# A change to a kernel

A Trainium2 kernel in Tile for eight cores. Each change is traced through the code before it is run; then its result is given, and at the end why.

## The inputs

From the reference program:

~~~python
D_MODEL = 2048
BATCH = 1
SEQ = 512
DEPTH = 1
CHUNK = 64
D_MIX = D_MODEL
D_LRU = D_MIX // 2
D_POOL = D_MIX - D_LRU
LRU_HEADS = 16
LRU_HEAD_DIM = D_LRU // LRU_HEADS
CONV_WIDTH = 4
LRU_C = 8.0
POOL_WINDOWS = (2, 4, 8, 16)
POOL_GROUPS = len(POOL_WINDOWS)
POOL_GROUP_DIM = D_POOL // POOL_GROUPS
D_FF = ((8 * D_MODEL + 3 * 256 - 1) // (3 * 256)) * 256
N_MOD = 6
EPS = 1e-6
kernel_name = "hybrid_rglru_pool_swiglu_adaln"
_drawn_inputs = setup_float32
def setup_float32(seed: int = 0) -> dict:
    key = jax.random.key(0)
    ks = jax.random.split(key, 24)
    f32 = jnp.float32
    nrm = lambda k, shape, s: jax.random.normal(k, shape, f32) * s
    a0 = jax.random.uniform(ks[12], (DEPTH, D_LRU), f32, 0.9, 0.999)
    s0 = a0 ** (1.0 / LRU_C)
    lam = jnp.log(s0) - jnp.log1p(-s0)
    return {
        "x": nrm(ks[0], (BATCH, SEQ, D_MODEL), 1.0),
        "c": nrm(ks[1], (BATCH, D_MODEL), 1.0),
        "w_ada": nrm(ks[2], (DEPTH, D_MODEL, N_MOD * D_MODEL), 0.5 * D_MODEL ** -0.5),
        "b_ada": nrm(ks[3], (DEPTH, N_MOD * D_MODEL), 0.02),
        "g_norm_mix": 1.0 + nrm(ks[4], (DEPTH, D_MODEL), 0.05),
        "w_in": nrm(ks[5], (DEPTH, D_MODEL, 2 * D_LRU + D_POOL), D_MODEL ** -0.5),
        "w_conv": nrm(ks[6], (DEPTH, CONV_WIDTH, D_LRU), CONV_WIDTH ** -0.5),
        "b_conv": nrm(ks[7], (DEPTH, D_LRU), 0.02),
        "w_rg_a": nrm(ks[8], (DEPTH, LRU_HEADS, LRU_HEAD_DIM, LRU_HEAD_DIM), LRU_HEAD_DIM ** -0.5),
        "b_rg_a": nrm(ks[9], (DEPTH, D_LRU), 0.02),
        "w_rg_i": nrm(ks[10], (DEPTH, LRU_HEADS, LRU_HEAD_DIM, LRU_HEAD_DIM), LRU_HEAD_DIM ** -0.5),
        "b_rg_i": nrm(ks[11], (DEPTH, D_LRU), 0.02),
        "lru_lambda": lam,
        "w_pool": nrm(ks[13], (DEPTH, POOL_GROUPS, POOL_GROUP_DIM, POOL_GROUP_DIM), POOL_GROUP_DIM ** -0.5),
        "ls_pool": 1.0 + nrm(ks[14], (DEPTH, POOL_GROUPS, POOL_GROUP_DIM), 0.1),
        "w_out": nrm(ks[15], (DEPTH, D_MIX, D_MODEL), D_MIX ** -0.5),
        "g_norm_ffn": 1.0 + nrm(ks[16], (DEPTH, D_MODEL), 0.05),
        "w_ffn_gate": nrm(ks[17], (DEPTH, D_MODEL, D_FF), D_MODEL ** -0.5),
        "w_ffn_up": nrm(ks[18], (DEPTH, D_MODEL, D_FF), D_MODEL ** -0.5),
        "w_ffn_down": nrm(ks[19], (DEPTH, D_FF, D_MODEL), D_FF ** -0.5),
        "g_norm_final": 1.0 + nrm(ks[20], (D_MODEL,), 0.05),
    }
def setup_float32(seed=0):
    import zlib
    import numpy as np
    out = dict(_drawn_inputs(seed))
    spreads = {}
    factors = {'g_norm_mix': 3.609,
     'b_conv': 4.122,
     'b_rg_a': 25.373,
     'b_rg_i': 8.0,
     'ls_pool': 2.951,
     'g_norm_ffn': 3.991}
    for name, (base, spread) in spreads.items():
        noise = np.random.default_rng([zlib.crc32(name.encode()), seed]).standard_normal(out[name].shape)
        drawn = base * np.exp(spread * noise) if base else spread * noise
        out[name] = __import__('jax').numpy.asarray(drawn.astype(out[name].dtype))
    for name, factor in factors.items():
        out[name] = (out[name] * factor).astype(out[name].dtype)
    return out
def setup_inputs():
    return {k: jnp.asarray(v).astype(jnp.bfloat16) for k, v in setup_float32(0).items()}
~~~

## The kernel

This version passes the check below.

~~~python
import ml_dtypes
import numpy as np
import concourse.bass as bass
from concourse import mybir
CORES = ("core_a", "core_b", "hbm")
F = mybir.ActivationFunctionType
A = mybir.AluOpType
BF = mybir.dt.bfloat16
F32 = mybir.dt.float32
EPS = 1e-6
def input_shard_spec():
    last = (None, CORES)
    return {
        "g_norm_mix": last,
        "g_norm_ffn": last,
        "w_conv": (None, None, CORES),
        "b_conv": last,
        "b_rg_a": last,
        "b_rg_i": last,
        "lru_lambda": last,
        "w_rg_a": (None, CORES, None, None),
        "w_rg_i": (None, CORES, None, None),
        "w_out": (None, None, CORES),
        "w_ffn_gate": (None, None, CORES),
        "w_ffn_up": (None, None, CORES),
        "w_ffn_down": (None, None, CORES),
        "g_norm_final": (CORES,),
    }
def pool_bands():
    out = np.zeros((8, 128, 272), np.float32)
    s = np.arange(128)[:, None]
    t = np.arange(128)[None, :]
    for r in range(8):
        w = 2 ** (r // 2 + 1)
        inside = (s <= t) & (s > t - w)
        out[r, :, 0:128] = inside / np.minimum(t + 1, w) - (s == t)
        out[r, :, 128:256] = inside / w - (s == t)
        t2 = np.arange(16)[None, :] + 128
        out[r, :, 256:272] = (s > t2 - w) / w
    return out.astype(ml_dtypes.bfloat16)
def kernel(tc, ins, outs):
    nc = tc.nc
    out = outs[0][0]
    T = 256
    K = 1024
    band_dram = nc.inline_tensor(pool_bands(), name="pool_bands")
    ident_dram = nc.inline_tensor(np.eye(128).astype(ml_dtypes.bfloat16), name="ident128")
    dve, act, pe, pool, sp = nc.vector, nc.scalar, nc.tensor, nc.gpsimd, nc.sync
    E = mybir.EngineType
    X = mybir.AxisListType.X
    with tc.sbuf_pool(name="keep", bufs=1) as keep, \
         tc.sbuf_pool(name="r1", bufs=1) as r1, \
         tc.sbuf_pool(name="r2", bufs=1) as r2p, \
         tc.sbuf_pool(name="r3", bufs=1) as r3, \
         tc.sbuf_pool(name="r4", bufs=1) as r4, \
         tc.psum_pool(name="ps", bufs=8) as psp, \
         tc.manual_schedule(engines={E.PE, E.Activation, E.DVE, E.Pool, E.SP}):
        def ps_tile(dtype=F32):
            return psp.tile([128, 512 if dtype == F32 else 1024], dtype, tag="ps", name="ps")
        def kt(shape, dtype, name, bufs=None):
            return keep.tile(shape, dtype, name=name, tag=name, bufs=bufs)
        place = {"xrb": 40 * K, "hst": 40 * K + 2112}
        at = 40 * K + 2112 + 2048
        for n, b in (("xc", 1024), ("gr", 1024), ("gl", 1024), ("tr", 1024), ("ti", 1024), ("a", 1024), ("tn", 1024), ("xcb", 512), ("x1", 1024), ("sq2", 512), ("x1b2", 512)):
            place[n] = at
            at += 2 * b
        place["xn"] = place["tr"]
        def et(shape, dtype, name, bufs=None):
            if name in place:
                return r2p.tile(shape, dtype, name=name, tag=name, bufs=bufs, offset=place[name])
            return kt(shape, dtype, name, bufs)
        st1g = kt([128, 8, 4], F32, "st1g")
        s2g = kt([128, 8, 2], F32, "s2g")
        hg = [r1.tile([128, 8, 2, T], BF, name=f"hg{c}", offset=8 * K * c) for c in range(2)]
        yg = [r2p.tile([128, 8, 2, T], BF, name=f"yg{c}", offset=8 * K * c) for c in range(2)]
        sg = [kt([128, 8, 2], F32, f"sg{c}") for c in range(2)]
        zg = [kt([128, 8, 2, T], BF, f"zg{c}") for c in range(2)]
        def meet(shared, n):
            return tc.collective(replica_groups=[list(range(8))], shared_outs=[t[:] for t in shared], sems=n)
        AG3 = "R p f -> S p R f"
        AG4 = "R p j f -> S p R j f"
        first = meet([st1g, s2g, *hg, *yg, *sg, *zg], 10)
        cc = first.__enter__()
        sems = list(cc.sems)
        def gather(dst, src, pat):
            s = sems.pop(0)
            cc.remote_dma_broadcast_einops(dst[:], src[:], remote_sem=s, repeat=pat)
            cc.wait_inc(s, 16, acquire=[dst[:]])
        DEPTH = 3
        queued = []
        sync_dep = mybir.DependencyInfo(mybir.DependencyClass.Sync, mybir.DependencyReason.DATA)
        def load(o, i):
            d = sp.dma_start(out=o, in_=i)
            if len(queued) >= DEPTH:
                tc.add_manual_dep(d.ins, queued[-DEPTH].ins.name, sync_dep, reason="queue depth")
            queued.append(d)
        wo = r4.tile([128, 16, 256], BF, name="wo", offset=0)
        wov = ins["w_out"][0].rearrange("(k p) m -> p k m", p=128)
        def load_wo(k):
            load(wo[:, k:k + 4, :], wov[:, k:k + 4, :])
        crow = kt([16, 128], BF, "crow")
        prow = kt([20, 128], BF, "prow")
        ident = kt([128, 128], BF, "ident")
        wpl = r3.tile([128, 8, 256], BF, name="wpl", offset=0)
        wplv = ins["w_pool"][0].rearrange("g (h c) d -> c (g h) d", c=128)
        act.dma_start(out=crow[:], in_=ins["c"][0].rearrange("(j p) -> j p", p=128))
        act.dma_start(out=ident[:], in_=ident_dram[:, :])
        act.dma_start(out=wpl[:, 0:4], in_=wplv[:, 0:4])
        pool.dma_start(out=prow[0:4, :], in_=ins["w_conv"][0])
        for i, n in enumerate(("b_conv", "b_rg_a", "b_rg_i", "lru_lambda")):
            (pool if i % 2 else act).dma_start(out=prow[4 + i:5 + i, :], in_=ins[n][:, :])
        act.dma_start(out=prow[8:10, :], in_=ins["g_norm_mix"][0].rearrange("(j p) -> j p", p=128))
        act.dma_start(out=prow[10:12, :], in_=ins["g_norm_ffn"][0].rearrange("(j p) -> j p", p=128))
        pool.dma_start(out=prow[12:20, :], in_=ins["ls_pool"][0].rearrange("g (j p) -> (g j) p", p=128))
        pid = sp.partition_id()
        xs = kt([128, 4, 256], BF, "xs")
        load(xs[:], ins["x"][0].rearrange("(t p) (r m) -> p t r m", p=128, r=8)[:, :, bass.ds(pid, 1), :].rearrange("p t r m -> p t (r m)"))
        badar = kt([6, 256], BF, "badar")
        bview = ins["b_ada"][0].rearrange("(t r m) -> t r m", t=6, r=8)
        sp.dma_start(out=badar[:], in_=bview[:, bass.ds(pid, 1), :].rearrange("t r m -> t (r m)"))
        aview = ins["w_ada"][0].rearrange("(k p) (t r m) -> p k t r m", p=128, t=6, r=8)
        def load_ada(t):
            if t == 5:
                w = kt([128, 16, 256], BF, "ada5")
            else:
                w = r2p.tile([128, 16, 256], BF, name="ada", tag="ada", bufs=3, offset=16 * K)
            for k in range(0, 16, 4):
                load(w[:, k:k + 4, :], aview[:, k:k + 4, t, bass.ds(pid, 1), :].rearrange("p k r m -> p k (r m)"))
            return w
        ada = {1: load_ada(1), 0: load_ada(0)}
        win = [r1.tile([128, 16, 128], BF, name=f"win{c}", offset=16 * K + 4 * K * c) for c in range(3)]
        wiv = ins["w_in"][0].rearrange("(k p) (c r m) -> p k c r m", p=128, c=3, r=8)
        def load_win(c):
            for k in range(0, 16, 4):
                load(win[c][:, k:k + 4, :], wiv[:, k:k + 4, c, bass.ds(pid, 1), :].rearrange("p k r m -> p k (r m)"))
        load_win(0)
        wra = kt([128, 128], BF, "wra")
        wri = kt([128, 128], BF, "wri")
        pool.memset(wra[:], 0.0)
        pool.memset(wri[:], 0.0)
        for h in range(2):
            q = slice(64 * h, 64 * h + 64)
            sp.dma_start(out=wra[q, q], in_=ins["w_rg_a"][0, h])
            sp.dma_start(out=wri[q, q], in_=ins["w_rg_i"][0, h])
        load_win(1)
        band = kt([128, 272], BF, "band")
        sp.dma_start(out=band[:], in_=band_dram[bass.ds(pid, 1), :, :].rearrange("r p t -> p (r t)"))
        load_win(2)
        load_wo(8)
        load_wo(12)
        load(wpl[:, 4:8], wplv[:, 4:8])
        ada[2] = load_ada(2)
        load_wo(0)
        load_wo(4)
        ada[4] = load_ada(4)
        ada[3] = load_ada(3)
        bgt2 = kt([1, 256], BF, "bgt2")
        sp.dma_start(out=bgt2[:], in_=bview[5:6, bass.ds(pid, 1), :].rearrange("t r m -> t (r m)"))
        gfr = kt([1, 256], BF, "gfr")
        sp.dma_start(out=gfr[:], in_=ins["g_norm_final"][:].rearrange("(o m) -> o m", o=1))
        guv = [ins[n][0].rearrange("(k p) f -> p k f", p=128) for n in ("w_ffn_gate", "w_ffn_up")]
        gu = []
        for k in range(0, 16, 2):
            g = r1.tile([128, 2, 1408], BF, name=f"gu{k}", offset=2816 * (14 - k))
            load(g[:, :, 0:704], guv[0][:, k:k + 2, :])
            load(g[:, :, 704:1408], guv[1][:, k:k + 2, :])
            gu += [g[:, 0, :], g[:, 1, :]]
        ada[5] = load_ada(5)
        dn = kt([128, 8, 5, 256], BF, "dn")
        dnh = kt([64, 8, 256], BF, "dnh")
        dv = ins["w_ffn_down"][0].rearrange("(r f) d -> r f d", r=8)
        load(dnh[:], dv[:, 640:704].rearrange("r p d -> p r d"))
        for r in range(8):
            load(dn[:, r], dv[r, 0:640].rearrange("(j p) d -> p j d", p=128))
        ones = kt([128, 128], BF, "ones")
        epst = kt([128, 1], F32, "epst")
        xrb = et([128, 515], F32, "xrb")
        dve.memset(epst[:], EPS)
        dve.memset(ones[:], 1.0)
        dve.memset(xrb[:, 0:3], 0.0)
        warm = kt([128, 1], F32, "warm")
        act.activation(warm[:], epst[:], F.Tanh)
        pt = ps_tile(BF)
        pe.transpose(pt[:, 0:16], crow[:, :], ident[0:16, 0:16])
        pcc = kt([128, 16], F32, "pcc")
        dve.tensor_copy(pcc[:], pt[:, 0:16])
        cth = kt([128, 16], F32, "c_th")
        cact = kt([128, 16], BF, "cact")
        act.activation(cth[:], pcc[:], F.Tanh, scale=0.5)
        dve.scalar_tensor_tensor(cth[:], cth[:], 1.0, pcc[:], op0=A.add, op1=A.mult)
        dve.tensor_scalar(cact[:], cth[:], 0.5, None, op0=A.mult)
        pt = ps_tile(BF)
        for j in range(2):
            pe.transpose(pt[:, 6 * j:6 * j + 6], badar[:, 128 * j:128 * j + 128], ident[0:6, 0:6])
        bada = kt([128, 2, 6], F32, "bada")
        dve.tensor_copy(bada[:].rearrange("p j t -> p (j t)"), pt[:, 0:12])
        pt = ps_tile(BF)
        pe.transpose(pt[:, 0:20], prow[:, :], ident[0:20, 0:20])
        pc = kt([128, 20], F32, "pc")
        dve.tensor_copy(pc[:], pt[:, 0:20])
        wcv = [pc[:, i:i + 1] for i in range(4)]
        bconv, lam = pc[:, 4:5], pc[:, 7:8]
        sm = kt([128, 16], F32, "sm")
        ab, e, w1, d, eq, ls, s4, n4, ha, hi = [sm[:, i:i + 1] for i in range(10)]
        dve.scalar_tensor_tensor(ab, lam, -1.0, lam, op0=A.mult, op1=A.min)
        ssq = kt([128, 4], F32, "ssq")
        junk = kt([128, 256], BF, "junk", bufs=2)
        act.activation(e, ab, F.Exp)
        act.activation(w1, e, F.Ln, bias=1.0)
        for t in range(4):
            dve.scalar_tensor_tensor(junk[:], xs[:, t, :], 1.0, xs[:, t, :], op0=A.mult, op1=A.mult, accum_out=ssq[:, t:t + 1])
        gather(st1g, ssq, AG3)
        xsT = kt([128, 2, 512], BF, "xsT")
        for j in range(2):
            p = ps_tile(BF)
            for t in range(4):
                pe.transpose(p[:, 128 * t:128 * t + 128], xs[:, t, 128 * j:128 * j + 128], ident[:])
            act.activation(xsT[:, j, :], p[:, 0:512], F.Copy)
        def rstd_rows(stat, n):
            r = kt([128, 4], F32, "rrow", bufs=3)
            dve.tensor_reduce(r[:, 0:n], stat[:].rearrange("p r t -> p t r"), axis=X, op=A.add)
            act.activation(r[:, 0:n], r[:, 0:n], F.Sqrt, scale=1.0 / 2048, bias=epst[:])
            dve.reciprocal(r[:, 0:n], r[:, 0:n])
            p = ps_tile()
            for i in range(n):
                g = kt([128, 128], BF, "diag", bufs=4)
                dve.tensor_scalar(g[:], ident[:], r[:, i:i + 1], None, op0=A.mult)
                pe.matmul(p[:, 128 * i:128 * i + 128], ones[:], g[:], start=True, stop=True)
            return p
        mod = kt([128, 2, 6], F32, "mod")
        gs1 = kt([128, 2], F32, "gs1")
        xn = et([128, 2, 512], F32, "xn")
        hb = [kt([128, 2, T], BF, f"hb{c}") for c in range(2)]
        def ada_cols(t):
            p = ps_tile()
            for k4 in range(0, 16, 4):
                for j in range(2):
                    for k in range(k4, k4 + 4):
                        pe.matmul(p[:, j:j + 1], ada[t][:, k, 128 * j:128 * j + 128], cact[:, k:k + 1], start=k == 0 and j == 0, stop=k == 15 and j == 1)
            dve.tensor_tensor(mod[:, :, t], p[:, 0:2], bada[:, :, t], op=A.add)
        def warm_pe(n):
            p = ps_tile()
            for i in range(n):
                pe.matmul(p[:, 0:256], ones[:], xsT[:, 0, 0:256], start=True, stop=True)
        def norm_in(c):
            for j in range(2):
                dve.tensor_tensor(xn[:, j, T * c:T * c + T], xsT[:, j, T * c:T * c + T], rows[:, T * c:T * c + T], op=A.mult)
        def modulate_in(c):
            for j in range(2):
                dve.tensor_scalar(hb[c][:, j, :], xn[:, j, T * c:T * c + T], gs1[:, j:j + 1], mod[:, j, 0:1], op0=A.mult, op1=A.add)
            gather(hg[c], hb[c], AG4)
        ada_cols(1)
        dve.scalar_tensor_tensor(gs1[:], mod[:, :, 1], 1.0, pc[:, 8:10], op0=A.add, op1=A.mult)
        dve.tensor_scalar(d, e, 1.0, -1.0, op0=A.add, op1=A.add)
        dve.tensor_scalar(eq, d, 0.0, None, op0=A.is_equal)
        dve.tensor_tensor(d, d, eq, op=A.add)
        dve.reciprocal(d, d)
        dve.tensor_tensor(w1, w1, d, op=A.mult)
        dve.tensor_tensor(w1, w1, eq, op=A.add)
        dve.tensor_tensor(w1, w1, e, op=A.mult)
        dve.tensor_scalar(ls, lam, 0.0, None, op0=A.min)
        dve.tensor_tensor(ls, ls, w1, op=A.subtract)
        dve.tensor_scalar(s4, ls, 4.0, None, op0=A.mult)
        dve.tensor_scalar(n4, ls, -4.0, None, op0=A.mult)
        dve.tensor_scalar(ha, pc[:, 5:6], 0.5, None, op0=A.mult)
        dve.tensor_scalar(hi, pc[:, 6:7], 0.5, None, op0=A.mult)
        rows = rstd_rows(st1g, 4)
        act.activation(warm[:], epst[:], F.Tanh)
        norm_in(0)
        ada_cols(0)
        modulate_in(0)
        norm_in(1)
        warm_pe(16)
        hst = et([128, 512], F32, "hst")
        xpt = kt([128, 4, 128], BF, "xpt")
        yt = [kt([128, 2, T], BF, f"yt{c}") for c in range(2)]
        def ft(n, dt=F32):
            return et([128, T], dt, n, bufs=2)
        def hk(c, k):
            return hg[c][:, k // 2, k % 2, :]
        def mix(c):
            lo = 3 + T * c
            pr, pg = ps_tile(), ps_tile()
            for k in range(16):
                pe.matmul(pr[:, 0:T], win[0][:, k, :], hk(c, k), start=k == 0, stop=k == 15)
            act.activation(xrb[:, lo:lo + T], pr[:, 0:T], F.Copy)
            xc, xcb = ft("xc"), ft("xcb", BF)
            act.activation(xc[:], pr[:, 0:T], F.Identity, scale=wcv[3], bias=bconv)
            for i in (2, 1, 0):
                dve.scalar_tensor_tensor(xc[:], xrb[:, lo - 3 + i:lo - 3 + i + T], wcv[i], xc[:], op0=A.mult, op1=A.add)
            dve.tensor_copy(xcb[:], xc[:])
            if c == 0:
                modulate_in(1)
            for k in range(16):
                pe.matmul(pg[:, 0:T], win[1][:, k, :], hk(c, k), start=k == 0, stop=k == 15)
            q = ps_tile()
            pe.matmul(q[:, 0:T], wra[:], xcb[:], start=True, stop=True)
            pe.matmul(q[:, T:2 * T], wri[:], xcb[:], start=True, stop=True)
            tr, ti, a, tn, gr, gl = [ft(n) for n in ("tr", "ti", "a", "tn", "gr", "gl")]
            act.activation(gr[:], pg[:, 0:T], F.Copy)
            act.activation(gl[:], gr[:], F.Square)
            pool.tensor_scalar(gl[:], gl[:], 0.044715 * 0.7978845608028654, 0.7978845608028654, op0=A.mult, op1=A.add)
            pool.tensor_tensor(gl[:], gl[:], gr[:], op=A.mult)
            act.activation(tr[:], q[:, 0:T], F.Tanh, scale=0.5, bias=ha)
            act.activation(a[:], tr[:], F.Exp, scale=s4, bias=s4)
            act.activation(tn[:], tr[:], F.Tanh, scale=n4, bias=n4)
            act.activation(ti[:], q[:, T:2 * T], F.Tanh, scale=0.5, bias=hi)
            act.activation(gl[:], gl[:], F.Tanh)
            dve.tensor_tensor(tr[:], a[:], a[:], op=A.mult)
            dve.scalar_tensor_tensor(tn[:], tr[:], 1.0, tn[:], op0=A.add, op1=A.mult)
            dve.scalar_tensor_tensor(ti[:], ti[:], 1.0, xc[:], op0=A.add, op1=A.mult)
            act.activation(tn[:], tn[:], F.Sqrt, scale=0.25)
            if c:
                fold_pool()
            for t in (2 * c, 2 * c + 1):
                p = ps_tile()
                for k in range(16):
                    pe.matmul(p[:, 0:128], hk(c, k)[:, 128 * (t % 2):128 * (t % 2) + 128], win[2][:, k, :], start=k == 0, stop=k == 15)
                act.activation(xpt[:, t, :], p[:, 0:128], F.Copy)
            dve.scalar_tensor_tensor(gl[:], gl[:], 1.0, gr[:], op0=A.add, op1=A.mult)
            dve.tensor_tensor(ti[:], ti[:], tn[:], op=A.mult)
            init = 0.0 if c == 0 else hst[:, T - 1:T]
            dve.tensor_tensor_scan(hst[:, T * c:T * c + T], a[:], ti[:], init, A.mult, A.add)
            dve.scalar_tensor_tensor(yt[c][:, 0, :], hst[:, T * c:T * c + T], 0.5, gl[:], op0=A.mult, op1=A.mult)
            p = ps_tile()
            for t in (2 * c, 2 * c + 1):
                b0 = 0 if t == 0 else 128
                o = 128 * (t % 2)
                pe.matmul(p[:, o:o + 128], xpt[:, t, :], band[:, b0:b0 + 128], start=True, stop=t == 0)
                if t:
                    pe.matmul(p[:, o:o + 16], xpt[:, t - 1, :], band[:, 256:272], start=False, stop=True)
            dve.tensor_copy(yt[c][:, 1, :], p[:, 0:T])
            gather(yg[c], yt[c], AG4)
            if c == 0:
                act.activation(warm[:], epst[:], F.Tanh)
        wpT = r3.tile([128, 4, 2, 256], BF, name="wpT", offset=4 * K)
        w2 = kt([128, 8, 256], BF, "w2")
        def fold_pool():
            for g in range(4):
                p = ps_tile(BF)
                for dt in range(2):
                    for h in range(2):
                        pe.transpose(p[:, 256 * dt + 128 * h:256 * dt + 128 * h + 128], wpl[:, 2 * g + h, 128 * dt:128 * dt + 128], ident[:])
                for dt in range(2):
                    dve.tensor_scalar(wpT[:, g, dt, :], p[:, 256 * dt:256 * dt + 256], pc[:, 12 + 2 * g + dt:13 + 2 * g + dt], None, op0=A.mult)
            for g in range(4):
                p = ps_tile()
                for h in range(2):
                    for dt in range(2):
                        pe.matmul(p[:, 256 * h:256 * h + 256], wpT[:, g, dt, 128 * h:128 * h + 128], wo[:, 8 + 2 * g + dt, :], start=dt == 0, stop=dt == 1)
                act.activation(w2[:, 2 * g:2 * g + 2, :].rearrange("p h m -> p (h m)"), p[:, 0:512], F.Copy)
        mix(0)
        mix(1)
        x1k = kt([128, 4, 256], BF, "x1k")
        gs2 = kt([128, 2], F32, "gs2")
        sh2 = kt([128, 2], F32, "sh2")
        def out_matmuls(c):
            p = ps_tile()
            for half, w in ((1, w2), (0, wo)):
                for j in range(2):
                    for r in range(8):
                        pe.matmul(p[:, T * j:T * j + T], w[:, r, 128 * j:128 * j + 128], yg[c][:, r, half, :], start=half == 1 and j == 0 and r == 0, stop=half == 0 and j == 1 and r == 7)
            return p
        def out_stats(c, p):
            x1 = []
            st = kt([128, 2], F32, f"st{c}")
            s = et([128, 2, T], BF, "sq2", bufs=1)
            for j in range(2):
                x = et([128, T], F32, "x1", bufs=2)
                dve.scalar_tensor_tensor(x[:], p[:, T * j:T * j + T], mod[:, j, 2:3], xsT[:, j, T * c:T * c + T], op0=A.mult, op1=A.add)
                act.activation(s[:, j, :], x[:], F.Square)
                x1.append(x)
            p = ps_tile()
            for i in range(2):
                for j in range(2):
                    pe.matmul(p[:, i:i + 1], s[:, j, 128 * i:128 * i + 128], ones[:, 0:1], start=j == 0, stop=j == 1)
            dve.tensor_copy(st[:], p[:, 0:2])
            gather(sg[c], st, AG3)
            return x1
        def out_gather(c, x1):
            z = kt([128, 2, T], BF, f"z{c}")
            for j in range(2):
                dve.tensor_scalar(z[:, j, :], x1[j][:], gs2[:, j:j + 1], None, op0=A.mult)
            gather(zg[c], z, AG4)
        def out_tokens(c, x1):
            b = et([128, 2, T], BF, "x1b2", bufs=1)
            for j in range(2):
                act.activation(b[:, j, :], x1[j][:], F.Copy)
            p = ps_tile(BF)
            for i in range(2):
                for j in range(2):
                    pe.transpose(p[:, 256 * i + 128 * j:256 * i + 128 * j + 128], b[:, j, 128 * i:128 * i + 128], ident[:])
            act.activation(x1k[:, 2 * c:2 * c + 2, :].rearrange("p t m -> p (t m)"), p[:, 0:512], F.Copy)
        cb = r3.tile([128, 16, 128], BF, name="cb", offset=0)
        for k in range(16):
            pool.tensor_scalar(cb[:, k, :], ones[:], cact[:, k:k + 1], None, op0=A.mult)
        ada_cols(2)
        po = out_matmuls(0)
        ada_cols(4)
        dve.scalar_tensor_tensor(gs2[:], mod[:, :, 4], 1.0, pc[:, 10:12], op0=A.add, op1=A.mult)
        x1 = out_stats(0, po)
        out_gather(0, x1)
        out_tokens(0, x1)
        ada_cols(3)
        dve.tensor_copy(sh2[:], mod[:, :, 3])
        gather(s2g, sh2, AG3)
        po = out_matmuls(1)
        x1 = out_stats(1, po)
        out_gather(1, x1)
        out_tokens(1, x1)
        warm_pe(16)
        def norm_rows(c):
            p = rstd_rows(sg[c], 2)
            rb = kt([128, T], BF, f"rb{c}")
            act.activation(rb[:], p[:, 0:T], F.Copy)
            return rb
        def norm_tile(c, k, rb):
            h = zg[c][:, k // 2, k % 2, :]
            dve.tensor_tensor(h, h, rb[:], op=A.mult)
            dve.tensor_scalar(h, h, s2g[:, k // 2, k % 2:k % 2 + 1], None, op0=A.add)
        def gu_w(k, m):
            return gu[k][:, 128 * m:128 * m + 128]
        def zk(c, k):
            return zg[c][:, k // 2, k % 2, :]
        rb = norm_rows(0)
        acc = [ps_tile() for _ in range(6)]
        def acc_half(m):
            return acc[m][:, 0:T] if m < 6 else acc[m - 6][:, T:2 * T]
        for k in range(16):
            norm_tile(0, k, rb)
            for m in (5, 0, 6, 1, 7, 2, 8, 3, 9, 4, 10):
                pe.matmul(acc_half(m), gu_w(k, m), zk(0, k), start=k == 0 and m < 6, stop=k == 15 and m >= 5)
        first.__exit__(None, None, None)
        rb1 = norm_rows(1)
        for k in range(16):
            norm_tile(1, k, rb1)
        act.activation(warm[:], epst[:], F.Silu)
        gt2 = kt([128, 256], F32, "gt2")
        gfb = kt([128, 256], F32, "gfb")
        def gt2_rows():
            p = ps_tile()
            for k in range(16):
                pe.matmul(p[:, 0:256], cb[:, k, :], ada[5][:, k, :], start=k == 0, stop=False)
            pe.matmul(p[:, 0:256], ones[0:1, :], bgt2[:], start=False, stop=True)
            pe.matmul(p[:, 256:512], ones[0:1, :], gfr[:], start=True, stop=True)
            dve.tensor_copy(gt2[:], p[:, 0:256])
            dve.tensor_copy(gfb[:], p[:, 256:512])
        fh, fg = [], []
        for c, o in ((0, 16 * K), (1, 0)):
            fh.append(r2p.tile([64, 8, T], BF, name=f"fh{c}", offset=o))
            fg.append([r2p.tile([128, 8, T], BF, name=f"fg{c}_{j}", offset=(o + 4 * K * (j + 1)) if c == 0 or j < 3 else 4 * K * (10 + j - 3)) for j in range(5)])
        og = [r2p.tile([128, 8, 256], BF, name=f"og{t}", offset=48 * K + 4 * K * t) for t in range(4)]
        osg = [kt([128, 8, 1], F32, f"osg{t}") for t in range(4)]
        second = meet([*fg[0], *fg[1], *fh, *og, *osg], 20)
        cc = second.__enter__()
        sems = list(cc.sems)
        def gate_silu(pgate, n=128):
            g = keep.tile([n, T], BF, name="fsil", tag=f"fsil{n}", bufs=3 if n == 128 else 1)
            act.activation(g[:], pgate, F.Silu)
            return g
        def multiply(c, j, g, lo, hi):
            n = 64 if j == 5 else 128
            f = keep.tile([n, T], BF, name="fo", tag="fo", bufs=3)
            dve.tensor_tensor(f[0:64, :], g[0:64, :], lo[64:128, :], op=A.mult)
            if j < 5:
                dve.tensor_tensor(f[64:128, :], g[64:128, :], hi[0:64, :], op=A.mult)
            gather(fh[c] if j == 5 else fg[c][j], f, AG3)
        g5 = gate_silu(acc[5][0:64, 0:T], 64)
        for j in range(5):
            g = gate_silu(acc[j][:, 0:T])
            multiply(0, j, g, acc[5][:, 0:T] if j == 0 else acc[j - 1][:, T:2 * T], acc[j][:, T:2 * T])
        multiply(0, 5, g5, acc[4][:, T:2 * T], None)
        prev = None
        for j in (5, 0, 1, 2, 3, 4):
            p = ps_tile()
            for h, m in ((0, 5),) if j == 5 else ((0, j), (1, 6 + j)):
                for k in range(16):
                    pe.matmul(p[:, T * h:T * h + T], gu_w(k, m), zk(1, k), start=k == 0, stop=k == 15)
            if j == 5:
                g5 = gate_silu(p[0:64, 0:T], 64)
                prev = p[:, 0:T]
            else:
                g = gate_silu(p[:, 0:T])
                multiply(1, j, g, prev, p[:, T:2 * T])
                prev = p[:, T:2 * T]
            if j == 2:
                gt2_rows()
        multiply(1, 5, g5, prev, None)
        act.activation(warm[:], epst[:], F.Sqrt)
        def down(t):
            c, i = t // 2, t % 2
            ts = slice(128 * i, 128 * i + 128)
            p = ps_tile()
            n = 0
            for j in (0, 1, 2, 3, 4, 5):
                for r in range(8):
                    lhs = fh[c][:, r, ts] if j == 5 else fg[c][j][:, r, ts]
                    rhs = dnh[:, r, :] if j == 5 else dn[:, r, j, :]
                    pe.matmul(p[:, 0:256], lhs, rhs, start=n == 0, stop=n == 47)
                    n += 1
            x2 = kt([128, 256], F32, "x2", bufs=2)
            dve.tensor_tensor(x2[:], p[:, 0:256], gt2[:], op=A.mult)
            dve.tensor_tensor(x2[:], x2[:], x1k[:, t, :], op=A.add)
            s = kt([128, 1], F32, f"fs{t}")
            act.activation(junk[:], x2[:], F.Square, accum_out=s[:])
            o = kt([128, 256], BF, "ot", bufs=2)
            dve.tensor_tensor(o[:], x2[:], gfb[:], op=A.mult)
            gather(osg[t], s, AG3)
            gather(og[t], o, AG3)
        def final(t):
            r = kt([128, 1], F32, f"fr{t}")
            dve.tensor_reduce(r[:], osg[t][:].rearrange("p r o -> p (o r)"), axis=X, op=A.add)
            act.activation(r[:], r[:], F.Sqrt, scale=1.0 / 2048, bias=epst[:])
            dve.reciprocal(r[:], r[:])
            o = r4.tile([128, 2048], BF, name="ofin", tag="ofin", bufs=2, offset=0)
            src = og[t][:].rearrange("p r m -> p (r m)")
            dve.tensor_scalar(o[:, 0:1280], src[:, 0:1280], r[:], None, op0=A.mult)
            act.activation(o[:, 1280:2048], src[:, 1280:2048], F.Copy, scale=r[:])
            sp.dma_start(out=out[128 * t:128 * t + 128, :], in_=o[:])
        for t in range(4):
            down(t)
            if t:
                final(t - 1)
        final(3)
        second.__exit__(None, None, None)
~~~

## The check

Each version is built for the chip and then run in the instruction-level simulator with its race detector on. The run must end, and the outputs must be finite and agree with the reference within bounds. A version can fail by a data race, a semaphore race, a deadlock, NaN or inf, wrong values, a read of memory that it has not written, or a refusal by the build. The simulator fills memory that was never written with NaN and refuses most reads of bytes that still belong to an earlier tile. Tile gives a tile its slot at its first write; tiles of one tag take their slots in the order in which the code first writes them, while other ready work may be reordered; a deadlock over slots is found when the kernel is built.

## Change 1, to the kernel above

~~~diff
--- before.py
+++ after.py
@@ -61,10 +61,11 @@
             return keep.tile(shape, dtype, name=name, tag=name, bufs=bufs)
         place = {"xrb": 40 * K, "hst": 40 * K + 2112}
         at = 40 * K + 2112 + 2048
-        for n, b in (("xc", 1024), ("gr", 1024), ("gl", 1024), ("tr", 1024), ("ti", 1024), ("a", 1024), ("tn", 1024), ("xcb", 512), ("x1", 1024), ("sq2", 512), ("x1b2", 512)):
+        for n, b in (("xc", 1024), ("gr", 1024), ("gl", 1024), ("tr", 1024), ("ti", 1024), ("a", 1024), ("tn", 1024), ("xcb", 512), ("sq2", 512), ("x1b2", 512)):
             place[n] = at
             at += 2 * b
         place["xn"] = place["tr"]
+        place["x1"] = place["xc"]
         def et(shape, dtype, name, bufs=None):
             if name in place:
                 return r2p.tile(shape, dtype, name=name, tag=name, bufs=bufs, offset=place[name])
@@ -86,14 +87,18 @@
             s = sems.pop(0)
             cc.remote_dma_broadcast_einops(dst[:], src[:], remote_sem=s, repeat=pat)
             cc.wait_inc(s, 16, acquire=[dst[:]])
-        DEPTH = 3
+        QUEUE = 2.6
         queued = []
         sync_dep = mybir.DependencyInfo(mybir.DependencyClass.Sync, mybir.DependencyReason.DATA)
-        def load(o, i):
+        def load(o, i, us=0.76):
             d = sp.dma_start(out=o, in_=i)
-            if len(queued) >= DEPTH:
-                tc.add_manual_dep(d.ins, queued[-DEPTH].ins.name, sync_dep, reason="queue depth")
-            queued.append(d)
+            ahead = 0.0
+            for q, t in reversed(queued):
+                if ahead >= QUEUE:
+                    tc.add_manual_dep(d.ins, q.ins.name, sync_dep, reason="queue depth")
+                    break
+                ahead += t
+            queued.append((d, us))
         wo = r4.tile([128, 16, 256], BF, name="wo", offset=0)
         wov = ins["w_out"][0].rearrange("(k p) m -> p k m", p=128)
         def load_wo(k):
@@ -105,13 +110,24 @@
         wplv = ins["w_pool"][0].rearrange("g (h c) d -> c (g h) d", c=128)
         act.dma_start(out=crow[:], in_=ins["c"][0].rearrange("(j p) -> j p", p=128))
         act.dma_start(out=ident[:], in_=ident_dram[:, :])
-        act.dma_start(out=wpl[:, 0:4], in_=wplv[:, 0:4])
+        epst = kt([128, 1], F32, "epst")
+        warm = kt([128, 1], F32, "warm")
+        dve.memset(epst[:], EPS)
+        act.activation(warm[:], epst[:], F.Tanh)
         pool.dma_start(out=prow[0:4, :], in_=ins["w_conv"][0])
         for i, n in enumerate(("b_conv", "b_rg_a", "b_rg_i", "lru_lambda")):
             (pool if i % 2 else act).dma_start(out=prow[4 + i:5 + i, :], in_=ins[n][:, :])
         act.dma_start(out=prow[8:10, :], in_=ins["g_norm_mix"][0].rearrange("(j p) -> j p", p=128))
         act.dma_start(out=prow[10:12, :], in_=ins["g_norm_ffn"][0].rearrange("(j p) -> j p", p=128))
         pool.dma_start(out=prow[12:20, :], in_=ins["ls_pool"][0].rearrange("g (j p) -> (g j) p", p=128))
+        wra = kt([128, 128], BF, "wra")
+        wri = kt([128, 128], BF, "wri")
+        pool.memset(wra[:], 0.0)
+        pool.memset(wri[:], 0.0)
+        for h in range(2):
+            q = slice(64 * h, 64 * h + 64)
+            pool.dma_start(out=wra[q, q], in_=ins["w_rg_a"][0, h])
+            pool.dma_start(out=wri[q, q], in_=ins["w_rg_i"][0, h])
         pid = sp.partition_id()
         xs = kt([128, 4, 256], BF, "xs")
         load(xs[:], ins["x"][0].rearrange("(t p) (r m) -> p t r m", p=128, r=8)[:, :, bass.ds(pid, 1), :].rearrange("p t r m -> p t (r m)"))
@@ -134,52 +150,40 @@
             for k in range(0, 16, 4):
                 load(win[c][:, k:k + 4, :], wiv[:, k:k + 4, c, bass.ds(pid, 1), :].rearrange("p k r m -> p k (r m)"))
         load_win(0)
-        wra = kt([128, 128], BF, "wra")
-        wri = kt([128, 128], BF, "wri")
-        pool.memset(wra[:], 0.0)
-        pool.memset(wri[:], 0.0)
-        for h in range(2):
-            q = slice(64 * h, 64 * h + 64)
-            sp.dma_start(out=wra[q, q], in_=ins["w_rg_a"][0, h])
-            sp.dma_start(out=wri[q, q], in_=ins["w_rg_i"][0, h])
+        load(wpl[:, 0:4], wplv[:, 0:4])
+        load(wpl[:, 4:8], wplv[:, 4:8])
         load_win(1)
         band = kt([128, 272], BF, "band")
         sp.dma_start(out=band[:], in_=band_dram[bass.ds(pid, 1), :, :].rearrange("r p t -> p (r t)"))
         load_win(2)
         load_wo(8)
         load_wo(12)
-        load(wpl[:, 4:8], wplv[:, 4:8])
         ada[2] = load_ada(2)
         load_wo(0)
         load_wo(4)
         ada[4] = load_ada(4)
         ada[3] = load_ada(3)
-        bgt2 = kt([1, 256], BF, "bgt2")
-        sp.dma_start(out=bgt2[:], in_=bview[5:6, bass.ds(pid, 1), :].rearrange("t r m -> t (r m)"))
         gfr = kt([1, 256], BF, "gfr")
         sp.dma_start(out=gfr[:], in_=ins["g_norm_final"][:].rearrange("(o m) -> o m", o=1))
         guv = [ins[n][0].rearrange("(k p) f -> p k f", p=128) for n in ("w_ffn_gate", "w_ffn_up")]
         gu = []
         for k in range(0, 16, 2):
             g = r1.tile([128, 2, 1408], BF, name=f"gu{k}", offset=2816 * (14 - k))
-            load(g[:, :, 0:704], guv[0][:, k:k + 2, :])
-            load(g[:, :, 704:1408], guv[1][:, k:k + 2, :])
+            load(g[:, :, 0:704], guv[0][:, k:k + 2, :], 1.06)
+            load(g[:, :, 704:1408], guv[1][:, k:k + 2, :], 1.06)
             gu += [g[:, 0, :], g[:, 1, :]]
         ada[5] = load_ada(5)
         dn = kt([128, 8, 5, 256], BF, "dn")
-        dnh = kt([64, 8, 256], BF, "dnh")
+        dnh = kt([128, 4, 256], BF, "dnh")
         dv = ins["w_ffn_down"][0].rearrange("(r f) d -> r f d", r=8)
-        load(dnh[:], dv[:, 640:704].rearrange("r p d -> p r d"))
+        for h in range(2):
+            load(dnh[64 * h:64 * h + 64], dv[h::2, 640:704].rearrange("r p d -> p r d"), 0.4)
         for r in range(8):
             load(dn[:, r], dv[r, 0:640].rearrange("(j p) d -> p j d", p=128))
         ones = kt([128, 128], BF, "ones")
-        epst = kt([128, 1], F32, "epst")
         xrb = et([128, 515], F32, "xrb")
-        dve.memset(epst[:], EPS)
         dve.memset(ones[:], 1.0)
         dve.memset(xrb[:, 0:3], 0.0)
-        warm = kt([128, 1], F32, "warm")
-        act.activation(warm[:], epst[:], F.Tanh)
         pt = ps_tile(BF)
         pe.transpose(pt[:, 0:16], crow[:, :], ident[0:16, 0:16])
         pcc = kt([128, 16], F32, "pcc")
@@ -189,6 +193,17 @@
         act.activation(cth[:], pcc[:], F.Tanh, scale=0.5)
         dve.scalar_tensor_tensor(cth[:], cth[:], 1.0, pcc[:], op0=A.add, op1=A.mult)
         dve.tensor_scalar(cact[:], cth[:], 0.5, None, op0=A.mult)
+        ssq = kt([128, 4], F32, "ssq")
+        junk = kt([128, 256], BF, "junk", bufs=2)
+        for t in range(4):
+            dve.scalar_tensor_tensor(junk[:], xs[:, t, :], 1.0, xs[:, t, :], op0=A.mult, op1=A.mult, accum_out=ssq[:, t:t + 1])
+        gather(st1g, ssq, AG3)
+        xsT = kt([128, 2, 512], BF, "xsT")
+        for j in range(2):
+            p = ps_tile(BF)
+            for t in range(4):
+                pe.transpose(p[:, 128 * t:128 * t + 128], xs[:, t, 128 * j:128 * j + 128], ident[:])
+            act.activation(xsT[:, j, :], p[:, 0:512], F.Copy)
         pt = ps_tile(BF)
         for j in range(2):
             pe.transpose(pt[:, 6 * j:6 * j + 6], badar[:, 128 * j:128 * j + 128], ident[0:6, 0:6])
@@ -203,19 +218,7 @@
         sm = kt([128, 16], F32, "sm")
         ab, e, w1, d, eq, ls, s4, n4, ha, hi = [sm[:, i:i + 1] for i in range(10)]
         dve.scalar_tensor_tensor(ab, lam, -1.0, lam, op0=A.mult, op1=A.min)
-        ssq = kt([128, 4], F32, "ssq")
-        junk = kt([128, 256], BF, "junk", bufs=2)
         act.activation(e, ab, F.Exp)
-        act.activation(w1, e, F.Ln, bias=1.0)
-        for t in range(4):
-            dve.scalar_tensor_tensor(junk[:], xs[:, t, :], 1.0, xs[:, t, :], op0=A.mult, op1=A.mult, accum_out=ssq[:, t:t + 1])
-        gather(st1g, ssq, AG3)
-        xsT = kt([128, 2, 512], BF, "xsT")
-        for j in range(2):
-            p = ps_tile(BF)
-            for t in range(4):
-                pe.transpose(p[:, 128 * t:128 * t + 128], xs[:, t, 128 * j:128 * j + 128], ident[:])
-            act.activation(xsT[:, j, :], p[:, 0:512], F.Copy)
         def rstd_rows(stat, n):
             r = kt([128, 4], F32, "rrow", bufs=3)
             dve.tensor_reduce(r[:, 0:n], stat[:].rearrange("p r t -> p t r"), axis=X, op=A.add)
@@ -251,6 +254,13 @@
             gather(hg[c], hb[c], AG4)
         ada_cols(1)
         dve.scalar_tensor_tensor(gs1[:], mod[:, :, 1], 1.0, pc[:, 8:10], op0=A.add, op1=A.mult)
+        rows = rstd_rows(st1g, 4)
+        act.activation(w1, e, F.Ln, bias=1.0)
+        act.activation(warm[:], epst[:], F.Tanh)
+        norm_in(0)
+        ada_cols(0)
+        modulate_in(0)
+        norm_in(1)
         dve.tensor_scalar(d, e, 1.0, -1.0, op0=A.add, op1=A.add)
         dve.tensor_scalar(eq, d, 0.0, None, op0=A.is_equal)
         dve.tensor_tensor(d, d, eq, op=A.add)
@@ -264,12 +274,6 @@
         dve.tensor_scalar(n4, ls, -4.0, None, op0=A.mult)
         dve.tensor_scalar(ha, pc[:, 5:6], 0.5, None, op0=A.mult)
         dve.tensor_scalar(hi, pc[:, 6:7], 0.5, None, op0=A.mult)
-        rows = rstd_rows(st1g, 4)
-        act.activation(warm[:], epst[:], F.Tanh)
-        norm_in(0)
-        ada_cols(0)
-        modulate_in(0)
-        norm_in(1)
         warm_pe(16)
         hst = et([128, 512], F32, "hst")
         xpt = kt([128, 4, 128], BF, "xpt")
@@ -290,7 +294,7 @@
                 dve.scalar_tensor_tensor(xc[:], xrb[:, lo - 3 + i:lo - 3 + i + T], wcv[i], xc[:], op0=A.mult, op1=A.add)
             dve.tensor_copy(xcb[:], xc[:])
             if c == 0:
-                modulate_in(1)
+                fold_scale()
             for k in range(16):
                 pe.matmul(pg[:, 0:T], win[1][:, k, :], hk(c, k), start=k == 0, stop=k == 15)
             q = ps_tile()
@@ -309,9 +313,9 @@
             dve.tensor_tensor(tr[:], a[:], a[:], op=A.mult)
             dve.scalar_tensor_tensor(tn[:], tr[:], 1.0, tn[:], op0=A.add, op1=A.mult)
             dve.scalar_tensor_tensor(ti[:], ti[:], 1.0, xc[:], op0=A.add, op1=A.mult)
+            if c == 0:
+                modulate_in(1)
             act.activation(tn[:], tn[:], F.Sqrt, scale=0.25)
-            if c:
-                fold_pool()
             for t in (2 * c, 2 * c + 1):
                 p = ps_tile()
                 for k in range(16):
@@ -333,9 +337,10 @@
             gather(yg[c], yt[c], AG4)
             if c == 0:
                 act.activation(warm[:], epst[:], F.Tanh)
+                fold_pool()
         wpT = r3.tile([128, 4, 2, 256], BF, name="wpT", offset=4 * K)
         w2 = kt([128, 8, 256], BF, "w2")
-        def fold_pool():
+        def fold_scale():
             for g in range(4):
                 p = ps_tile(BF)
                 for dt in range(2):
@@ -343,6 +348,7 @@
                         pe.transpose(p[:, 256 * dt + 128 * h:256 * dt + 128 * h + 128], wpl[:, 2 * g + h, 128 * dt:128 * dt + 128], ident[:])
                 for dt in range(2):
                     dve.tensor_scalar(wpT[:, g, dt, :], p[:, 256 * dt:256 * dt + 256], pc[:, 12 + 2 * g + dt:13 + 2 * g + dt], None, op0=A.mult)
+        def fold_pool():
             for g in range(4):
                 p = ps_tile()
                 for h in range(2):
@@ -354,19 +360,19 @@
         x1k = kt([128, 4, 256], BF, "x1k")
         gs2 = kt([128, 2], F32, "gs2")
         sh2 = kt([128, 2], F32, "sh2")
-        def out_matmuls(c):
-            p = ps_tile()
-            for half, w in ((1, w2), (0, wo)):
-                for j in range(2):
+        def out_matmuls(c, cols, p=None):
+            p = p or ps_tile()
+            for j in cols:
+                for half, w in ((1, w2), (0, wo)):
                     for r in range(8):
-                        pe.matmul(p[:, T * j:T * j + T], w[:, r, 128 * j:128 * j + 128], yg[c][:, r, half, :], start=half == 1 and j == 0 and r == 0, stop=half == 0 and j == 1 and r == 7)
+                        pe.matmul(p[:, T * j:T * j + T], w[:, r, 128 * j:128 * j + 128], yg[c][:, r, half, :], start=half == 1 and r == 0, stop=half == 0 and r == 7)
             return p
         def out_stats(c, p):
             x1 = []
             st = kt([128, 2], F32, f"st{c}")
             s = et([128, 2, T], BF, "sq2", bufs=1)
             for j in range(2):
-                x = et([128, T], F32, "x1", bufs=2)
+                x = et([128, T], F32, "x1", bufs=4)
                 dve.scalar_tensor_tensor(x[:], p[:, T * j:T * j + T], mod[:, j, 2:3], xsT[:, j, T * c:T * c + T], op0=A.mult, op1=A.add)
                 act.activation(s[:, j, :], x[:], F.Square)
                 x1.append(x)
@@ -391,24 +397,6 @@
                 for j in range(2):
                     pe.transpose(p[:, 256 * i + 128 * j:256 * i + 128 * j + 128], b[:, j, 128 * i:128 * i + 128], ident[:])
             act.activation(x1k[:, 2 * c:2 * c + 2, :].rearrange("p t m -> p (t m)"), p[:, 0:512], F.Copy)
-        cb = r3.tile([128, 16, 128], BF, name="cb", offset=0)
-        for k in range(16):
-            pool.tensor_scalar(cb[:, k, :], ones[:], cact[:, k:k + 1], None, op0=A.mult)
-        ada_cols(2)
-        po = out_matmuls(0)
-        ada_cols(4)
-        dve.scalar_tensor_tensor(gs2[:], mod[:, :, 4], 1.0, pc[:, 10:12], op0=A.add, op1=A.mult)
-        x1 = out_stats(0, po)
-        out_gather(0, x1)
-        out_tokens(0, x1)
-        ada_cols(3)
-        dve.tensor_copy(sh2[:], mod[:, :, 3])
-        gather(s2g, sh2, AG3)
-        po = out_matmuls(1)
-        x1 = out_stats(1, po)
-        out_gather(1, x1)
-        out_tokens(1, x1)
-        warm_pe(16)
         def norm_rows(c):
             p = rstd_rows(sg[c], 2)
             rb = kt([128, T], BF, f"rb{c}")
@@ -422,36 +410,62 @@
             return gu[k][:, 128 * m:128 * m + 128]
         def zk(c, k):
             return zg[c][:, k // 2, k % 2, :]
+        ada_cols(2)
+        po = out_matmuls(0, (0, 1))
+        ada_cols(4)
+        dve.scalar_tensor_tensor(gs2[:], mod[:, :, 4], 1.0, pc[:, 10:12], op0=A.add, op1=A.mult)
+        xa = out_stats(0, po)
+        out_gather(0, xa)
+        ada_cols(3)
+        dve.tensor_copy(sh2[:], mod[:, :, 3])
+        gather(s2g, sh2, AG3)
+        po = out_matmuls(1, (0,))
         rb = norm_rows(0)
+        out_matmuls(1, (1,), po)
+        for k in range(4):
+            norm_tile(0, k, rb)
+        xb = out_stats(1, po)
+        out_gather(1, xb)
+        for k in range(4, 16):
+            norm_tile(0, k, rb)
+        warm_pe(12)
         acc = [ps_tile() for _ in range(6)]
         def acc_half(m):
             return acc[m][:, 0:T] if m < 6 else acc[m - 6][:, T:2 * T]
         for k in range(16):
-            norm_tile(0, k, rb)
             for m in (5, 0, 6, 1, 7, 2, 8, 3, 9, 4, 10):
                 pe.matmul(acc_half(m), gu_w(k, m), zk(0, k), start=k == 0 and m < 6, stop=k == 15 and m >= 5)
+            if k == 2:
+                out_tokens(0, xa)
+            if k == 3:
+                out_tokens(1, xb)
+            if k == 9:
+                rb1 = norm_rows(1)
+                for kk in range(16):
+                    norm_tile(1, kk, rb1)
         first.__exit__(None, None, None)
-        rb1 = norm_rows(1)
-        for k in range(16):
-            norm_tile(1, k, rb1)
         act.activation(warm[:], epst[:], F.Silu)
         gt2 = kt([128, 256], F32, "gt2")
         gfb = kt([128, 256], F32, "gfb")
         def gt2_rows():
-            p = ps_tile()
-            for k in range(16):
-                pe.matmul(p[:, 0:256], cb[:, k, :], ada[5][:, k, :], start=k == 0, stop=False)
-            pe.matmul(p[:, 0:256], ones[0:1, :], bgt2[:], start=False, stop=True)
+            ada_cols(5)
+            p = ps_tile()
+            for j in range(2):
+                dh, dl = [kt([128, 128], BF, "diag", bufs=4) for _ in range(2)]
+                dve.tensor_scalar(dh[:], ident[:], mod[:, j, 5:6], None, op0=A.mult)
+                dve.scalar_tensor_tensor(dl[:], ident[:], mod[:, j, 5:6], dh[:], op0=A.mult, op1=A.subtract)
+                pe.matmul(p[:, 128 * j:128 * j + 128], ones[:], dh[:], start=True, stop=False)
+                pe.matmul(p[:, 128 * j:128 * j + 128], ones[:], dl[:], start=False, stop=True)
             pe.matmul(p[:, 256:512], ones[0:1, :], gfr[:], start=True, stop=True)
             dve.tensor_copy(gt2[:], p[:, 0:256])
             dve.tensor_copy(gfb[:], p[:, 256:512])
         fh, fg = [], []
         for c, o in ((0, 16 * K), (1, 0)):
-            fh.append(r2p.tile([64, 8, T], BF, name=f"fh{c}", offset=o))
+            fh.append(r2p.tile([128, 8, T], BF, name=f"fh{c}", offset=o))
             fg.append([r2p.tile([128, 8, T], BF, name=f"fg{c}_{j}", offset=(o + 4 * K * (j + 1)) if c == 0 or j < 3 else 4 * K * (10 + j - 3)) for j in range(5)])
         og = [r2p.tile([128, 8, 256], BF, name=f"og{t}", offset=48 * K + 4 * K * t) for t in range(4)]
         osg = [kt([128, 8, 1], F32, f"osg{t}") for t in range(4)]
-        second = meet([*fg[0], *fg[1], *fh, *og, *osg], 20)
+        second = meet([*fg[0], *fg[1], fh[0][0:64], fh[1][0:64], *og, *osg], 20)
         cc = second.__enter__()
         sems = list(cc.sems)
         def gate_silu(pgate, n=128):
@@ -464,7 +478,9 @@
             dve.tensor_tensor(f[0:64, :], g[0:64, :], lo[64:128, :], op=A.mult)
             if j < 5:
                 dve.tensor_tensor(f[64:128, :], g[64:128, :], hi[0:64, :], op=A.mult)
-            gather(fh[c] if j == 5 else fg[c][j], f, AG3)
+            gather(fh[c][0:64] if j == 5 else fg[c][j], f, AG3)
+        def pair_halves(c):
+            dve.tensor_copy(fh[c][64:128, 0:8:2, :], fh[c][0:64, 1:8:2, :])
         g5 = gate_silu(acc[5][0:64, 0:T], 64)
         for j in range(5):
             g = gate_silu(acc[j][:, 0:T])
@@ -485,6 +501,7 @@
                 prev = p[:, T:2 * T]
             if j == 2:
                 gt2_rows()
+                pair_halves(0)
         multiply(1, 5, g5, prev, None)
         act.activation(warm[:], epst[:], F.Sqrt)
         def down(t):
@@ -492,12 +509,14 @@
             ts = slice(128 * i, 128 * i + 128)
             p = ps_tile()
             n = 0
-            for j in (0, 1, 2, 3, 4, 5):
+            for j in range(5):
                 for r in range(8):
-                    lhs = fh[c][:, r, ts] if j == 5 else fg[c][j][:, r, ts]
-                    rhs = dnh[:, r, :] if j == 5 else dn[:, r, j, :]
-                    pe.matmul(p[:, 0:256], lhs, rhs, start=n == 0, stop=n == 47)
+                    pe.matmul(p[:, 0:256], fg[c][j][:, r, ts], dn[:, r, j, :], start=n == 0, stop=False)
                     n += 1
+            for r in range(4):
+                pe.matmul(p[:, 0:256], fh[c][:, 2 * r, ts], dnh[:, r, :], start=False, stop=r == 3)
+            if t:
+                final(t - 1)
             x2 = kt([128, 256], F32, "x2", bufs=2)
             dve.tensor_tensor(x2[:], p[:, 0:256], gt2[:], op=A.mult)
             dve.tensor_tensor(x2[:], x2[:], x1k[:, t, :], op=A.add)
@@ -507,6 +526,8 @@
             dve.tensor_tensor(o[:], x2[:], gfb[:], op=A.mult)
             gather(osg[t], s, AG3)
             gather(og[t], o, AG3)
+            if t == 0:
+                pair_halves(1)
         def final(t):
             r = kt([128, 1], F32, f"fr{t}")
             dve.tensor_reduce(r[:], osg[t][:].rearrange("p r o -> p (o r)"), axis=X, op=A.add)
@@ -519,7 +540,5 @@
             sp.dma_start(out=out[128 * t:128 * t + 128, :], in_=o[:])
         for t in range(4):
             down(t)
-            if t:
-                final(t - 1)
         final(3)
         second.__exit__(None, None, None)
~~~

### Trace

1. The diff, in order:
- `place`: `x1` leaves the list and gets `place["x1"] = place["xc"]`; the offsets after `xcb` shrink.
- `load` gains a time-weighted queue depth; `epst`/`warm` move up; `wra`/`wri` move to the Pool queue; the `wpl[:, 0:4]` load moves to SP; `bgt2` goes away; `dnh` becomes [128,4,256].
- `ssq`, `gather(st1g…)` and `xsT` move before `bada`; Ln moves after `rstd_rows`; the d/eq/w1 chain moves after `norm_in(1)`.
- `mix`: `fold_scale()` replaces the early `modulate_in(1)`, which moves after the `tr`, `tn`, `ti` DVE instructions; `fold_pool()` runs at the end of `mix(0)`.
- `out_matmuls` takes columns and a tile; `x1` has 4 buffers; the tail of the first collective is reordered; `cb` is removed.
- `gt2_rows` uses `ada_cols(5)` and diagonal tiles; `fh` is 128 partitions; `pair_halves` is added; `final(t-1)` moves inside `down(t)`.

2. Offsets. The base is 40960 + 2112 + 2048 = 45120. The regions are `xc` 45120, `gr` 47168, `gl` 49216, `tr` 51264, `ti` 53312, `a` 55360, `tn` 57408, `xcb` 59456, `sq2` 60480, `x1b2` 61504, ending at 62528. `x1` with 4 × 1024 covers 45120 to 49216, the space of `xc` and `gr`. `out_stats` first writes it after both `mix` calls, when the last reads of `xc` and `gr` are already earlier in the queues. Four x1 tiles use four slots, so holding `xa` across `out_stats(1, po)` needs no fifth.

3. `xn` is `[128, 2, 512]` F32, 4096 bytes at `place["tr"]`, hence 51264 to 55360. That is both slots of `tr` and both slots of `ti`. `norm_in` writes it; `modulate_in(0)` and `modulate_in(1)` read it. Who reads last, and is that read ahead of the first write of `tr`?

4. Before the change, `mix(0)` called `modulate_in(1)` right after the `xcb` copy, ahead of `act.activation(tr[:], q[:, 0:T], F.Tanh, …)`. The release of `xn` therefore depended only on DVE instructions ahead of anything that needs `tr`.

5. After the change, `mix(0)` on ACT has `act.activation(tr[:], q…)`, then `a`, `tn`, `ti`. On DVE the order is `xcb` copy, the eight `wpT` scalings, then `dve.tensor_tensor(tr[:], a[:], a[:])`, the `tn` one, `scalar_tensor_tensor(ti[:], …)`, and only then `modulate_in(1)` with two `tensor_scalar` reads of `xn[:, j, 256:512]`.

6. Dependencies by hand for c = 0. The first write of `tr` must take bytes in 51264 to 53312. The tile that owns them is `xn`, whose release depends on all its accessors, the last being `modulate_in(1)` j = 1. That DVE instruction sits behind `tensor_tensor(tr, a, a)`, which reads `a`; `a` is Exp of `tr`. The chain is: tr write waits for xn release, which waits for `modulate_in(1)`, which waits in DVE order for the square of `a`, which waits for the tr write. It is a cycle.

7. Can reordering break it? `tc.manual_schedule` names PE, Activation, DVE, Pool and SP, which reads as keeping the written order, and VectorE's queue is strict FIFO. Nothing lifts `modulate_in(1)` above the square.

8. Does the byte layout break it? `tr` slot 0 is `xn[:, 0, 0:256]` and `ti` slot 0 is `xn[:, 1, 0:256]`, both chunk 0, already consumed by `modulate_in(0)`. The values that `modulate_in(1)` reads lie in slot 1 of each, so data would survive. But ownership is by tile, with one release for the whole of `xn`; nothing printed releases half. The cycle in step 6 stands. If no wait were made, the later read of `xn` would still meet bytes partly given to another tile.

9. PSUM in `mix(0)` up to `q`: `pr`, four `fold_scale` banks, `pg`, `q` make seven at most. In the `acc` loop six banks are held, and `out_tokens` (two) and `norm_rows(1)` (one) share the other two; with allocation from a free pool the ninth tile takes a bank whose reader is ACT, ahead of nothing blocked. This closes under free-pool allocation.

10. `out_matmuls`: `start` at r = 0 of half 1 for each j. j = 1's `first_mm` clears the bank's bits, but j = 0's group of 16 is finished, and the Trainium skill's PSUM page says data is kept. Column 1 of chunk 1 goes to the same `po`, and `norm_rows(0)` uses another bank. In `gt2_rows` each j closes its dh/dl pair before the next `start`, so the sums are right too; `dl` restores the bf16 remainder.

11. `dnh`: h = 0 loads ranks 0,2,4,6 into partitions 0 to 63, h = 1 ranks 1,3,5,7 into 64 to 127. `pair_halves` copies odd ranks 1:8:2 of `fh` onto even indices 0:8:2 in partitions 64 to 127. `down` r = 3 reads `fh[c][:, 6, ts]` (ranks 6 and 7) against `dnh[:, 3, :]`. They match. `pair_halves(1)` stands in `down(0)`, ahead of `down(2)`; odd indices of the upper half are not read.

12. `fold_scale` reads `wpl`, whose eight groups are loaded before `win[1]`. `fold_pool` in `mix(0)` reads `wo[8:16]`, queued before `ada[2]`, and needs `wpT` from the same `mix(0)`. `ada[2]` takes the third ada slot. No second cycle appears. `wra` memsets and their DMAs touch the same tile, so Tile orders them.

13. Weighing: the arithmetic and the PSUM groups hold. The one fault is the moved `modulate_in(1)`: the live `xn` covers `tr` and `ti`, and its last reader is queued on DVE behind work that needs `tr`. It is the same on every schedule and met first, while slots are assigned at build. The forecast is a deadlock; the residual doubt is whether overlapping tiles are tracked by bytes, not by tile.

Verdict before the run: it deadlocks (chance of passing: 14 in 100).

### Result

The version deadlocked.

~~~text
concourse.bass_interp.DeadlockException: Deadlock detected!
Tile gu4_216 (needed by I-217, InstDMACopy from kernel.py::94) is waiting for a slot of tag 'offset=28160 bytes=5632 bufs=1 align_bytes=32' of pool 'r1' (bufs=1); live tiles on the bytes of that tag's free slots: win2_172.
Tile tr_507 (needed by I-517, InstActivation from kernel.py::308) is waiting for a slot of tag 'tr' (without tag= or offset=, a tile's tag is its name) of pool 'r2' (bufs=2); live tiles on the bytes of that tag's free slots: xn_299.
If tiles on the same bytes must be live at the same time, give one of them other bytes, for example with offset= or a larger ring window.
Core 0, ins I-218, InstDMACopy from kernel.py::94 deadlocked waiting for instruction I-217, InstDMACopy from kernel.py::94 to start in instruction I-218
Core 0, ins I-220, InstDMACopy from kernel.py::94 deadlocked waiting for instruction I-218, InstDMACopy from kernel.py::94 to start in instruction I-220
Core 0, ins I-227, InstDMACopy from kernel.py::94 deadlocked waiting for instruction I-221, InstDMACopy from kernels/tile_own_30f65a93f92
~~~

## Trying a fix

Step 6 found it: I-517 writes `tr_507` while `xn_299` lives; the `gu4_216` wait on `win2_172` follows, since `mix` cannot finish. A repair needs `xn` off every `mix` tile. `place["sq2"]` keeps the moved `modulate_in(1)` where the change put it.

~~~diff
--- before.py
+++ after.py
@@ -65,5 +65,5 @@
             place[n] = at
             at += 2 * b
-        place["xn"] = place["tr"]
+        place["xn"] = place["sq2"]
         place["x1"] = place["xc"]
         def et(shape, dtype, name, bufs=None):
~~~

`xn` now covers 60480 to 64576, past `xcb` and inside the 65536 that `og[3]` already reaches, so no space is added. `sq2` and `x1b2` are first written after both `mix` calls, and `og` in the second collective, all after `modulate_in(1)`. `win[2]` then frees its bytes for `gu4`. What remains is a fault hidden so far: the reordered tail with six `acc` banks, or `pair_halves` writing the unshared half of `fh`. Chance of passing: 77 in 100.

The patched version passed the check.

The pass confirms that `xn` off the bytes of `tr` and `ti` ends both waits, and that the reordered tail and `pair_halves` hid no failure; the patched version was not run on a chip. The patch cures the fault for the check and keeps the moved `modulate_in(1)`. It gives up no part of the change and adds no bytes. Another place to mend is that call, put back ahead of the square of `a`; this was not run. So "A repair needs `xn` off every `mix` tile" above was too strict: the kernel before change 1 passes with `xn` on the bytes of `tr` and `ti`.

## Why change 1 failed

The deciding rule is about slots: a tile gets its slot at its first write, and that write waits while an earlier tile on the slot's bytes is still live. One release, after the last use, covers the whole tile. In the earlier passing kernel the overlay held because `modulate_in(1)` stood right after the `xcb` copy, ahead on DVE of everything that needs the new tile.

On a chip. The build stops while the instructions are being ordered, so no program exists and nothing reaches a chip.

The trace in hindsight. The forecast was right, and steps 3 to 6 decided it.

One clause of step 8 is false: "the later read of `xn` would still meet bytes partly given to another tile". `modulate_in(1)` reads `xn[:, j, 256:512]`, bytes 52288 to 53312 and 54336 to 55360. Those are slot 1 of `tr` and `ti`, and by step 8's own layout `mix(0)` takes slot 0.

Step 7 rested on a reading of `tc.manual_schedule` ("which reads as keeping the written order"), and the deadlock agrees with it. Step 13's "the same on every schedule" rests on that written order: the link from `modulate_in(1)` back to the square is only DVE order, so code written with `modulate_in(1)` ahead of it has no circle. The result settles step 13's doubt: the message blocks slots by live tiles, not by the bytes still to be read.

Steps 9 to 12 found no second fault, and the patched version, which changes only the offset of `xn`, passed.

To carry over. When a change moves the last reader of a tile later, list every tile placed on the same bytes and check that the reader waits for no first write of one of them, whether through data or through the order of an engine's queue. An overlay through `offset=` is freed per tile, so bytes already consumed do not help.
